# A change to a kernel

A Trainium2 kernel in Tile for eight cores. Each change is traced through the code before it is run; then its result is given, and at the end why.

## The inputs

From the reference program:

~~~python
D_MODEL = 2048
BATCH = 1
SEQ = 512
DEPTH = 1
GRID_W = 64
CTX_LEN = 256
EPS = 1e-6
N_MOD = 6
M_HEADS = 4
M_HEAD_DIM = 256
M_WIDTH = M_HEADS * M_HEAD_DIM
M_CHUNK = 64
M_GATES = 4 * M_HEADS
M_COLS = 4 * M_WIDTH + M_GATES
CV_WIDTH = D_MODEL - M_WIDTH
CV_KSIZE = 31
CV_COLS = 2 * CV_WIDTH
D_MIX = M_WIDTH + CV_WIDTH
N_COLS = M_COLS + CV_COLS
PEER_HEADS = 8
PEER_NKEYS = 128
PEER_EXPERTS = PEER_NKEYS * PEER_NKEYS
PEER_QDIM = 256
PEER_HALF = PEER_QDIM // 2
PEER_TOPK = 16
PEER_BLOCK = 128
kernel_name = 'hybrid_mlstm_conformer_peer_dit'
_drawn_inputs = setup_float32
def setup_float32(seed: int = 0) -> dict:
    key = jax.random.key(0)
    ks = jax.random.split(key, 24)
    D = D_MODEL
    def nrm(k, shape, s):
        return jax.random.normal(k, shape, jnp.float32) * s
    gate_base = jnp.concatenate([jnp.zeros((M_HEADS,), jnp.float32), jnp.linspace(3.0, 6.0, M_HEADS, dtype=jnp.float32),
                                 jnp.zeros((M_HEADS,), jnp.float32), jnp.linspace(3.0, 6.0, M_HEADS, dtype=jnp.float32)])
    return {
        'x': nrm(ks[0], (BATCH, SEQ, D), 1.0),
        'c': nrm(ks[1], (BATCH, D), 1.0),
        'ctx': nrm(ks[2], (BATCH, CTX_LEN, D), 1.0),
        'c_ctx': nrm(ks[3], (D,), 1.0),
        'w_mod': nrm(ks[4], (DEPTH, D, N_MOD * D), 0.5 * D ** -0.5),
        'b_mod': nrm(ks[5], (DEPTH, N_MOD * D), 0.02),
        'g_mix': 1.0 + nrm(ks[6], (DEPTH, D), 0.02),
        'g_ffn': 1.0 + nrm(ks[7], (DEPTH, D), 0.02),
        'w_in': nrm(ks[8], (DEPTH, D, N_COLS), D ** -0.5),
        'b_gate': gate_base + nrm(ks[9], (DEPTH, M_GATES), 0.1),
        'g_mhn': 1.0 + nrm(ks[10], (DEPTH, M_WIDTH), 0.02),
        'conv_w': nrm(ks[11], (DEPTH, CV_KSIZE, CV_WIDTH), CV_KSIZE ** -0.5),
        'conv_b': nrm(ks[12], (DEPTH, CV_WIDTH), 0.02),
        'cn_g': 1.0 + nrm(ks[13], (DEPTH, CV_WIDTH), 0.02),
        'cn_b': nrm(ks[14], (DEPTH, CV_WIDTH), 0.02),
        'w_out': nrm(ks[15], (DEPTH, D_MIX, D), D_MIX ** -0.5),
        'w_query': nrm(ks[16], (DEPTH, D, PEER_HEADS * PEER_QDIM), D ** -0.5),
        'sub_keys': nrm(ks[17], (DEPTH, 2, PEER_NKEYS, PEER_HALF), PEER_HALF ** -0.5),
        'u_emb': nrm(ks[18], (DEPTH, PEER_EXPERTS, D), D ** -0.5),
        'v_emb': nrm(ks[19], (DEPTH, PEER_EXPERTS, D), 1.0),
        'g_final': 1.0 + nrm(ks[20], (D,), 0.02),
    }
def setup_float32(seed=0):
    import zlib
    import numpy as np
    out = dict(_drawn_inputs(seed))
    spreads = {}
    factors = {'g_mix': 3.34,
     'g_mhn': 67.899,
     'conv_b': 4.159,
     'cn_g': 56.284,
     'cn_b': 60.404,
     'g_final': 23.435,
     'g_ffn': 11.752}
    for name, (base, spread) in spreads.items():
        noise = np.random.default_rng([zlib.crc32(name.encode()), seed]).standard_normal(out[name].shape)
        drawn = base * np.exp(spread * noise) if base else spread * noise
        out[name] = __import__('jax').numpy.asarray(drawn.astype(out[name].dtype))
    for name, factor in factors.items():
        out[name] = (out[name] * factor).astype(out[name].dtype)
    return out
def setup_inputs():
    return {k: jnp.asarray(v).astype(jnp.bfloat16) for k, v in setup_float32(0).items()}
~~~

## The kernel

This version passes the check below. Parts that the changes do not touch are left out, as marked.

~~~python
import ml_dtypes
import numpy as np
import concourse.bass as bass
import concourse.tile as tile
from concourse import mybir
from concourse.kernels.custom_comms.mesh import (
    tile_mesh_allgather_device,
    tile_mesh_alltoall_device,
    tile_mesh_einops_device,
)
BF = mybir.dt.bfloat16
F32 = mybir.dt.float32
U32 = mybir.dt.uint32
ACT = mybir.ActivationFunctionType
OP = mybir.AluOpType
GROUPS = [list(range(8))]
EPS = 1e-6
BIG = 1e30
POOL = 190 * 1024
ALL8 = ("core_a", "core_b", "hbm")
ET = mybir.EngineType
def input_shard_spec():
    return {
        "w_out": (None, None, ALL8),
        "w_query": (None, None, ALL8),
        "u_emb": (None, ALL8, None),
        "v_emb": (None, ALL8, None),
        "b_gate": (None, None),
    }
def tables():
    ident = np.eye(128, dtype=np.float32)
    iota = np.tile(np.arange(128, dtype=np.float32)[None, :], (128, 1))
# ... lines 33 to 42 left out
def kernel(tc: tile.TileContext, ins: dict, outs: list) -> None:
# ... lines 44 to 55 left out
    def ag(o, i, pat, stream=None, **sizes):
        tile_mesh_allgather_device(tc, o, i, pat, sizes=sizes or None, replica_groups=GROUPS, stream=stream)
    def a2a(o, i, pat, stream=None, **sizes):
        tile_mesh_alltoall_device(tc, o, i, pat, sizes=sizes or None, replica_groups=GROUPS, stream=stream)
    from contextlib import ExitStack
    with ExitStack() as es:
        cp = es.enter_context(tc.sbuf_pool(name="cp", bufs=1))
        pp = es.enter_context(tc.psum_pool(name="pp", bufs=1))
        es.enter_context(tc.manual_schedule(engines={ET.PE, ET.DVE, ET.Activation, ET.SP}))
        dp = es.enter_context(tc.tile_pool(name="dp", bufs=1, space=bass.MemoryType.DRAM))
        size_of = {BF: 2, F32: 4, U32: 4}
        holes = [(0, POOL)]
        placed = {}
        def alloc(n, top=False):
            cand = [h for h in holes if h[1] - h[0] >= n]
            assert cand, (n, holes, sorted((v[0], v[1], k) for k, v in placed.items() if v[1] > 700))
            h = cand[-1] if top else cand[0]
            holes.remove(h)
            off = h[1] - n if top else h[0]
            rest = (h[0], off) if top else (off + n, h[1])
            if rest[1] > rest[0]:
                holes.append(rest)
            holes.sort()
            return off
        def give(off, n):
            holes.append((off, off + n))
            holes.sort()
            out_ = []
            for a, b in holes:
                if out_ and out_[-1][1] == a:
                    out_[-1] = (out_[-1][0], b)
                else:
                    out_.append((a, b))
            holes[:] = out_
        def T(shape, dt, name, bufs=1, top=False, off=None):
            n = int(np.prod(shape[1:])) * size_of[dt]
            n = (n + 31) // 32 * 32
            if name not in placed:
                placed[name] = (alloc(n * bufs, top) if off is None else off, n * bufs, off is None)
            return cp.tile(shape, dt, name=name, tag=name, bufs=bufs, offset=placed[name][0])
        def free(*names):
            for x in names:
                off, n, own = placed.pop(x)
                if own:
                    give(off, n)
        def after(dma, *insts):
            for x in insts:
                tc.add_manual_dep(
                    dma.ins, x.ins.name,
                    mybir.DependencyInfo(mybir.DependencyClass.Sync, mybir.DependencyReason.SCHED_ONLY),
                    reason="keep the queues free for the exchange",
                )
        def mm(shape=(128, 512), name="mm"):
            return pp.tile(list(shape), F32, name=name, tag="mm", bufs=3)
        def sm(shape=(128, 512), name="sm"):
            return pp.tile(list(shape), F32, name=name, tag="sm", bufs=3)
        def tpb(shape, name="tp"):
            return pp.tile(list(shape), BF, name=name, tag="tp", bufs=2)
        C_GFFN, C_GMHN, C_CB, C_CG, C_CBB, C_BM, C_CW = 0, 2, 4, 5, 6, 7, 15
# ... lines 115 to 117 left out
        def ldrow(t, r0, n, src, eng):
            return eng.dma_start(out=t[r0 : r0 + n, :], in_=src.rearrange("(a p) -> a p", p=128))
        def ld256(name, src):
            w = T([128, 16, 256], BF, name)
            return w, nc.sync.dma_start(out=w[:], in_=src)
        def ld128(name, c0):
            w = T([128, 16, 128], BF, name)
            return w, nc.sync.dma_start(out=w[:], in_=w_in[:, :, bass.ds(c0, 128)])
        def mod_cols(j):
            return w_mod[:, :, bass.ds(pid * 256 + j * 2048, 256)]
# ... lines 128 to 131 left out
        ldrow(rowsD, 0, 16, ins["g_mix"][0], nc.scalar)
        placed["wm1"] = (alloc(8192, True), 8192, True)
        xt = T([128, 6, 2048], BF, "xt", top=True)
        def ldx(p, h):
            hc = slice(h * 1024, h * 1024 + 1024)
            src = ins["x"][0][(p - 1) * 256 : p * 256, hc] if p else ins["ctx"][0][:, hc]
            return nc.sync.dma_start(out=xt[:, 2 * p : 2 * p + 2, hc], in_=src.rearrange("(a p) c -> p a c", p=128))
        ldx(0, 0)
# ... lines 140 to 151 left out
        SH = T([128, 16, 4], BF, "SH")
# ... lines 153 to 160 left out
        for nm, n in (("wk", 4096), ("wvg", 4224), ("wq", 8192), ("wca", 4096), ("wcb", 4096), ("wo", 8192), ("woS", 8192)):
            placed[nm] = (alloc(n), n, True)
        ldx(1, 0)
        wk = T([128, 16, 128], BF, "wk")
        def ldwk(h):
            return nc.sync.dma_start(out=wk[:, h * 8 : h * 8 + 8, :], in_=w_in[:, h * 8 : h * 8 + 8, bass.ds(pid * 128 + 1024, 128)])
# ... lines 167 to 181 left out
        def mod_mm(w):
            ps = sm((128, 2, 4), "mod_ps")
            for a in range(2):
                for k in range(16):
                    nc.tensor.matmul(ps[:, a, :], w[:, k, a * 128 : a * 128 + 128], sil[:, :, k], start=(k == 0), stop=(k == 15))
            return ps
        def mod_own(w, bias, name, between=None):
            ps = mod_mm(w)
            if between:
                between()
            return mod_ev(ps, bias, name)
        def mod_ev(ps, bias, name):
            t = T([128, 2, 2], F32, "modt", bufs=2)
            o = T([128, 2, 2], F32, name)
            nc.vector.tensor_copy(t[:], ps[:, :, 2:4])
            nc.vector.tensor_add(o[:], ps[:, :, 0:2], t[:])
            last[0] = nc.vector.tensor_tensor(o[:], o[:], bias.unsqueeze(2).to_broadcast([128, 2, 2]), op=OP.add)
            return o
        last = [None]
        def cols_d():
            cps_d = tpb([128, 20], "colsD_ps")
            nc.tensor.transpose(cps_d[:], rowsD[:], ident[:20, :20])
            nc.vector.tensor_copy(colsD[:], cps_d[:])
# ... lines 205 to 208 left out
        def xgroup(p, kg, eng):
            i = ngrp[0] = ngrp[0] + 1
            ps = pp.tile([128, 4, 256], BF, name="xps", tag=("tp", "sm")[i % 2], bufs=(2, 3)[i % 2])
            for k in range(4):
                for a in range(2):
                    kk = kg * 4 + k
                    nc.tensor.transpose(ps[:, k, a * 128 : a * 128 + 128], xt[:, 2 * p + a, kk * 128 : kk * 128 + 128], ident[:])
            dst = xT[:, kg * 4 : kg * 4 + 4, p * 256 : p * 256 + 256]
            return nc.scalar.copy(dst, ps[:]) if eng == "a" else nc.vector.tensor_copy(dst, ps[:])
        def stat(tt, h, eng):
            hc = slice(h * 1024, h * 1024 + 1024)
            if eng == "a":
                junk = T([128, 1024], BF, "junk", top=True)
                nc.scalar.activation(junk[:], xt[:, tt, hc], ACT.Square, accum_out=ss[:, tt, h : h + 1])
            else:
                junkv = T([128, 1024], BF, "junkv", top=True)
                return nc.vector.scalar_tensor_tensor(
                    junkv[:], xt[:, tt, hc], 1.0, xt[:, tt, hc], op0=OP.mult, op1=OP.mult, accum_out=ss[:, tt, h : h + 1]
                )
# ... lines 228 to 248 left out
        GROW = (0, 64, 32, 96)
# ... lines 250 to 253 left out
        for d in range(2):
            after(nc.gpsimd.memset(selm[32 * d : 32 * d + 1, d, :], 1.0), have_sc)
        placed["wm0"] = (alloc(8192, True), 8192, True)
        w_sh1, _ = ld256("wm0", mod_cols(0))
        wg = T([128, 16, 16], BF, "wg")
# ... lines 259 to 275 left out
        def sbc(k0, k1, v, n):
            return scol[:, k0:k1, v : v + 1].to_broadcast([128, k1 - k0, n])
        def kscale(c, between=None):
            ks = slice(4 * c, 4 * c + 4)
            ts = []
            for v in (1, 0):
                t = T([128, 4, 128], F32, f"kt{v}", bufs=2)
                nc.vector.tensor_tensor(t[:], wk[:, ks, :], sbc(4 * c, 4 * c + 4, v, 128), op=OP.mult)
                nc.scalar.copy(wkS[:, v, 0, ks, :], t[:])
                ts.append((v, t))
            if between:
                between()
            for v, t in ts:
                nc.vector.tensor_tensor(wkS[:, v, 1, ks, :], t[:], wkS[:, v, 0, ks, :], op=OP.subtract)
        def kmm(c):
            for v in (1, 0):
                s0, n = (256, 512) if v == 0 else (0, 256)
                for k in range(4 * c, 4 * c + 4):
                    for i in range(2):
                        nc.tensor.matmul(kps[v][:, 0:n], wkS[:, v, i, k, :], xT[:, k, s0 : s0 + n], start=(k == 0 and i == 0), stop=(k == 15 and i == 1))
        def vscale(v, eng):
            eng.tensor_tensor(wvS[:, v, :, 0:128], wvg[:, :, 0:128], sbc(0, 16, v, 128), op=OP.mult)
            gtmp = T([128, 16, 4], F32, "gtmp", bufs=2)
            eng.tensor_tensor(gtmp[:], wvg[:, :, 128:132], sbc(0, 16, v, 4), op=OP.mult)
            eng.tensor_copy(wvS[:, v, :, 128:132], gtmp[:])
            eng.tensor_tensor(wvS[:, v, :, 132:136], gtmp[:], wvS[:, v, :, 128:132], op=OP.subtract)
        def qscale(k0, k1):
            for k in range(k0, k1):
                nc.scalar.activation(wqS[:, 0, k, :], wq[:, k, :], ACT.Copy, scale=scol[:, k, 0:1])
                nc.vector.scalar_tensor_tensor(wqS[:, 1, k, :], wq[:, k, :], scol[:, k, 0:1], wqS[:, 0, k, :], op0=OP.mult, op1=OP.subtract)
# ... lines 306 to 322 left out
        def mod_sh():
            m_sh.append(mod_own(w_sh1, colsD[:, 16:18], "m_sh1"))
# ... lines 325 to 344 left out
        def vmm(b):
            ps = vps[b] = mm((128, 3, 136), "vps")
            for j in range(3):
                tt = b * 3 + j
                for k in range(16):
                    nc.tensor.matmul(ps[:, j, :], xT[:, k, tt * 128 : tt * 128 + 128], wvS[:, int(tt < 2), k, :], start=(k == 0), stop=(k == 15))
        vmm(1)
        qscale(0, 8)
        for j in range(4):
            nc.gpsimd.tensor_copy(wgz[:, :, GROW[j] : GROW[j] + 1], wvg[:, :, 128 + j : 129 + j])
        free("kt0", "kt1", "gtmp")
        Rbc = T([128, 768], F32, "Rbc")
        Ro = T([128, 256], F32, "Ro")
        Rq = T([128, 256], F32, "Rq")
        def bcast_rows(dst_ps, col):
            nc.tensor.matmul(dst_ps, col.to_broadcast([128, 128]), identf[:], start=True, stop=True)
# ... lines 361 to 366 left out
        nc.vector.tensor_scalar(Rq[:], Ro[:], 1.0 / 16, None, op0=OP.mult)
        free("xt", "junk", "junkv", "wm1", "sg", "silf", "scall")
        KT = T([128, 2, 2, 768], BF, "KT")
        QT = T([128, 2, 2, 256], BF, "QT")
        V = T([128, 6, 257], BF, "V")
# ... lines 372 to 378 left out
        def bias_cols(w, ct, name):
            ps = sm((128, 4), "bps")
            for k in range(16):
                nc.tensor.matmul(ps[:], w[:, k, ct * 128 : ct * 128 + 128], SH[:, k, :], start=(k == 0), stop=(k == 15))
            b = T([128, 2], F32, name)
            tmp = T([128, 2], F32, "btmp", bufs=2)
            nc.vector.tensor_copy(tmp[:], ps[:, 2:4])
            nc.vector.tensor_add(b[:], ps[:, 0:2], tmp[:])
            return b
        def evac_hl(ps, n, R, bias, hi_dst, lo_dst):
            t = T([128, 512], F32, "evt", bufs=3)
            nc.vector.tensor_tensor(t[:, 0:n], ps, R, op=OP.mult)
            nc.scalar.activation(hi_dst, t[:, 0:n], ACT.Identity, bias=bias)
            nc.vector.scalar_tensor_tensor(lo_dst, t[:, 0:n], bias, hi_dst, op0=OP.add, op1=OP.subtract)
# ... lines 393 to 397 left out
        w_late[2], _ = ld256("wm2", mod_cols(2))
        k_off = placed["wkS"][0]
        KTo = T([128, 2, 768], BF, "KTo", off=k_off + 0)
        Vo = T([128, 6, 128], BF, "Vo", off=k_off + 3072)
        kb = bias_cols(wk, 0, "kb")
        for v in range(2):
            s0, n = (256, 512) if v == 0 else (0, 256)
            evac_hl(kps[v][:, 0:n], n, Rbc[:, s0 : s0 + n], kb[:, v : v + 1], KTo[:, 0, s0 : s0 + n], KTo[:, 1, s0 : s0 + n])
        nc.gpsimd.tensor_tensor(wcaS[:], wca[:], sbc(0, 16, 0, 128), op=OP.mult)
        kd = dp.tile([8, 128, 2, 768], BF, name="kd", tag="kd")
# ... lines 408 to 415 left out
        after(nc.gpsimd.memset(gt[:], 0.0), have_sh)
        irow = T([64, 768], F32, "irow", off=k_off + 4608)
        frow = T([64, 768], F32, "frow", off=k_off + 7680)
        lf = T([64, 768], F32, "lf", off=k_off + 10752)
        Bc = T([64, 768], F32, "Bc")
        after(nc.gpsimd.memset(Bc[:], 0.0), have_sh)
# ... lines 422 to 452 left out
        def qproj(ct):
            qb = bias_cols(wq, ct, f"qb{ct}")
            nc.vector.tensor_scalar(qb[:], qb[:], 1.0 / 16, None, op0=OP.mult)
            ps = mm()
            for i in range(32):
                nc.tensor.matmul(ps[:, 0:256], wqS[:, i % 2, i // 2, ct * 128 : ct * 128 + 128], xT[:, i // 2, own], start=(i == 0), stop=(i == 31))
            qst.append((ps, qb))
        def qevac(ct):
            ps, qb = qst[ct]
            evac_hl(ps[:, 0:256], 256, Rq[:], qb[:, 0:1], QT[:, 0, ct, :], QT[:, 1, ct, :])
# ... lines 463 to 472 left out
        for tt in range(6):
            v = 1 if tt < 2 else 0
            vin = nc.vector.scalar_tensor_tensor(Vo[:, tt, :], vps[tt // 3][:, tt % 3, 0:128], rt[:, tt : tt + 1], vb[:, v, :], op0=OP.mult, op1=OP.add)
        qevac(0)
        nc.scalar.activation(lf[:], lf[:], ACT.Ln, bias=1.0)
        qproj(1)
        free("wm0")
        w_late[3], d = ld256("wm3", mod_cols(3))
        after(d, vin)
# ... lines 482 to 484 left out
        vd = dp.tile([8, 128, 6, 128], BF, name="vd", tag="vd")
# ... lines 486 to 489 left out
        def scan(dst, src, o0, o1):
            nc.vector.tensor_tensor_scan(dst[0:1, :], src[0:1, :], src[0:1, :], 0.0, op0=o0, op1=o1)
            a, b = slice(0, 256), slice(256, 768)
            nc.vector.tensor_tensor_scan(
                dst[32:33, a][:, ::-1], src[32:33, a][:, ::-1], src[32:33, a][:, ::-1], 0.0, op0=o0, op1=o1
            )
            nc.vector.tensor_tensor_scan(
                dst[32:33, b][:, ::-1], src[32:33, b][:, ::-1], src[32:33, b][:, ::-1], dst[32:33, 0:1], op0=o0, op1=o1
            )
# ... lines 499 to 517 left out
        m_sh2 = mod_own(w_late[3], cols[:, C_BM + 2 : C_BM + 4], "m_sh2")
        free("wm2", "wm3")
        sh2a = T([128, 8, 2], F32, "sh2a")
        ag(sh2a[:], m_sh2[:, :, 0], "R p c -> S p R c", "a")
# ... lines 522 to 525 left out
        def taps(j0, j1):
            for j in range(j0, j1):
                nc.tensor.matmul(cps[:].rearrange("p (a b) -> p a b", a=8), diag[:, j, :], upad[:, :, j : j + 64], start=(j == 0), stop=(j == 30))
# ... lines 529 to 541 left out
        nc.scalar.activation(emx[:], ecol_ps[:], ACT.Exp, scale=-1.0)
        free("m_sh1", "wk", "wvg", "wg", "wgz", "KTo", "Vo", "gt", "frow", "lf", "Bc", "vb")
        free("irow", "Mo", "exo", "selm", "Rq", "Rbc", "wq", "wca", "wcb", "wkS", "wvS", "wqS", "wcaS", "wcbS")
        give(placed["xT"][0], placed["xT"][1])
        uT_off = alloc(64 * 1024)
        un_off = alloc(12 * 1024)
        for j in (4, 5):
# ... lines 549 to 559 left out
        def fetch(gate=None):
            i = len(uns)
            if i < 16:
                if 3 <= i < 6:
                    un = T([128, 2048], BF, f"un{i}", off=uT_off + (i + 3) * 4096)
                elif 6 <= i < 10:
                    un = T([128, 2048], BF, f"un{i}", off=uT_off + (i + 6) * 4096)
                else:
                    un = T([128, 2048], BF, "un", bufs=3, off=un_off)
                d = nc.sync.dma_start(out=un[:], in_=u_e[i * 128 : i * 128 + 128, :])
                if gate:
                    after(d, gate)
                uns.append(un)
        def fill(n, act_only=False):
            for _ in range(n):
                i = len(uts)
                if i == 16:
                    return
                un = uns[i]
                uT = T([128, 16, 128], BF, f"uT{i}", off=uT_off + i * 4096)
                for kk in range(2):
                    ps = tpb([128, 8, 128])
                    for k in range(8):
                        nc.tensor.transpose(ps[:, k, :], un[:, (kk * 8 + k) * 128 : (kk * 8 + k + 1) * 128], ident[:])
                    if kk == 0 and not act_only:
                        nc.vector.tensor_copy(uT[:, 0:8, :], ps[:])
                    else:
                        nc.scalar.copy(uT[:, kk * 8 : kk * 8 + 8, :], ps[:])
                uts.append(uT)
                if len(uts) > 10:
                    fetch()
        def oproj(ct):
            ob = bias_cols(wo, ct, f"ob{ct}")
            ps = mm()
            for k in range(16):
                nc.tensor.matmul(ps[:, 0:256], woS[:, k, ct * 128 : ct * 128 + 128], xT[:, k, own], start=(k == 0), stop=(k == 15))
            t = T([128, 512], F32, "evt", bufs=3)
            nc.vector.tensor_tensor(t[:, 0:256], ps[:, 0:256], Ro[:], op=OP.mult)
            nc.scalar.activation(so[:, ct, :], t[:, 0:256], ACT.Sigmoid, bias=ob[:, 0:1])
        W = T([128, 2, 6, 256], F32, "W", off=uT_off + 48 * 1024)
        Ssb = T([128, 6, 256], F32, "Ssb", off=uT_off + 42 * 1024)
        Pb = T([128, 2, 6, 256], BF, "Pb", off=uT_off + 36 * 1024)
        def wcalc(st):
            for d in range(2):
                if st < 2:
                    nc.scalar.activation(W[:, d, st, :], Mb[:, d, :], ACT.Exp, scale=-1.0, bias=acol[:, st, d : d + 1])
                else:
                    nc.vector.scalar_tensor_tensor(
                        W[:, d, st, :], Mb[:, d, :], acol[:, st, d : d + 1], mask[:, d, st - 2, :], op0=OP.subtract, op1=OP.max
                    )
                    nc.scalar.activation(W[:, d, st, :], W[:, d, st, :], ACT.Exp, scale=-1.0)
        for st in (2, 0, 1, 3):
            wcalc(st)
        y = T([128, 2, 512], F32, "y", off=uT_off + 60 * 1024)
        cbias = cols[:, C_CB : C_CB + 1]
        nc.scalar.activation(y[:, 0, :], cps[:], ACT.Identity, bias=cbias)
# ... lines 616 to 618 left out
        def scores_qk(st):
            ps = mm()
            i = 0
            for a, b in ((0, 0), (1, 0), (0, 1)):
                for dt in range(2):
                    nc.tensor.matmul(ps[:, 0:256], KT[:, a, dt, st * 128 : st * 128 + 128], QT[:, b, dt, :], start=(i == 0), stop=(i == 5))
                    i += 1
            nc.scalar.copy(Ssb[:, st, :], ps[:, 0:256])
        m_sc2 = mod_own(w_late[4], cols[:, C_BM + 4 : C_BM + 6], "m_sc2")
        m_ga2 = mod_own(w_late[5], cols[:, C_BM + 6 : C_BM + 8], "m_ga2")
        free("wm4", "wm5")
        gs2 = T([128, 2], F32, "gs2")
        nc.vector.scalar_tensor_tensor(gs2[:], m_sc2[:, :, 0], 1.0, cols[:, C_GFFN : C_GFFN + 2], op0=OP.add, op1=OP.mult)
# ... lines 632 to 656 left out
        def rpow(x, eps, n):
            nc.gpsimd.tensor_scalar(x, x, eps, None, op0=OP.add)
            nc.gpsimd.tensor_tensor(x, x, mhalf[:, 0:n], op=OP.pow)
        def numer(d):
            for t2 in range(2):
                ps = nps[d, t2] = mm((128, 257), "nps")
                for st in range(6):
                    nc.tensor.matmul(ps[:], Pb[:, d, st, t2 * 128 : t2 * 128 + 128], V[:, st, :], start=(st == 0), stop=(st == 5))
        def numer_ev(d):
            for t2 in range(2):
# ... lines 667 to 670 left out
                if d == 0:
                    nc.vector.tensor_scalar(hfs[t2][:], ps[:, 0:256], di, None, op0=OP.mult)
                else:
                    nc.vector.scalar_tensor_tensor(hfs[t2][:], ps[:, 0:256], di, hfs[t2][:], op0=OP.mult, op1=OP.add)
                    hj = T([128, 256], BF, "hj", bufs=2)
                    nc.scalar.activation(hj[:], hfs[t2][:], ACT.Square, accum_out=hss[:, t2 : t2 + 1])
                    rpow(hss[:, t2 : t2 + 1], 256 * EPS, 1)
        def hi_lo(src, n, name):
            hl = T([128, 2, n], BF, name)
            nc.vector.tensor_copy(hl[:, 0, :], src)
            nc.vector.tensor_tensor(hl[:, 1, :], src, hl[:, 0, :], op=OP.subtract)
            return hl
        def bcast_hl(dst_ps, hl, c):
            for i in range(2):
                nc.tensor.matmul(dst_ps, hl[:, i, c : c + 1].to_broadcast([128, 128]), ident[:], start=(i == 0), stop=(i == 1))
        def pb(d):
            for st in range(6):
                nc.vector.tensor_mul(Pb[:, d, st, :], Ssb[:, st, :], W[:, d, st, :])
# ... lines 689 to 716 left out
        g_cv = nc.vector.tensor_mul(cvT[:], y[:, 0, :], y[:, 1, :])
        placed.pop("xT")
        h2_off = placed.pop("wo")[0]
        placed.pop("woS")
        free("Ro", "evt")
        free("W", "Ssb", "Pb", "KT", "QT", "mask", "diag", "Mb", "upad")
        ag(cvall[:], cvT[:], "R p t -> S p R t", "c")
        fill(1, act_only=True)
        hT_ps = pp.tile([128, 2, 256], BF, name="hT_ps", tag="mm", bufs=3)
# ... lines 726 to 748 left out
        nc.vector.tensor_copy(skT[:], sk_ps[:])
        free("dinv", "hss", "hf0", "hf1", "hj", "hn", "mT")
        free("V", "so")
        ops_ = [mm(name="x1_ps") for _ in range(2)]
        def oproj_mm(ct, k0, k1):
            for kt in range(k0, k1):
                rhs = cvall[:, kt, :] if kt < 8 else mall[:, (kt - 8) // 2 * 2 : (kt - 8) // 2 * 2 + 2, kt % 2, :]
                nc.tensor.matmul(ops_[ct][:], wout[:, (kt + 8) % 16, ct * 128 : ct * 128 + 128], rhs, start=(kt == 0), stop=(kt == 15))
        fill(2)
# ... lines 758 to 760 left out
        sq2_ps = sm((128, 2, 4), "sq2_ps")
        h2 = T([128, 2, 8, 512], BF, "h2", off=h2_off)
        sqs, x1gs = [], []
        for ct in range(2):
            oproj_mm(ct, 8, 16)
            nc.vector.scalar_tensor_tensor(x1T[:, ct, :], ops_[ct][:], m_ga1[:, ct, 0:1], xd[:, ct, :], op0=OP.mult, op1=OP.add)
            sq = T([128, 512], BF, "sq", bufs=2)
            x1g = T([128, 512], BF, "h2o", bufs=2)
            if ct:
                nc.scalar.activation(sq[:], x1T[:, ct, :], ACT.Square)
            g_x1 = nc.scalar.activation(x1g[:], x1T[:, ct, :], ACT.Copy, scale=gs2[:, ct : ct + 1])
            if not ct:
                nc.scalar.activation(sq[:], x1T[:, ct, :], ACT.Square)
                ag(h2[:, ct, :, :], x1g[:], "R p t -> S p R t", f"h{ct}")
            sqs.append(sq)
            x1gs.append(x1g)
        for ct in range(2):
            for tt in range(4):
                nc.tensor.matmul(sq2_ps[:, ct, tt : tt + 1], sqs[ct][:, tt * 128 : tt * 128 + 128], ones_b[:], start=True, stop=True)
        sqo = T([128, 8], F32, "sqo")
        nc.vector.tensor_copy(sqo[:], sq2_ps[:].rearrange("p a b -> p (a b)"))
        sqa = T([128, 16, 4], F32, "sqa")
        ag(sqa[:].rearrange("p (r c) t -> p r (c t)", r=8), sqo[:], "R p f -> S p R f", "h")
        ag(h2[:, 1, :, :], x1gs[1][:], "R p t -> S p R t", "h1")
        for _ in range(3):
            fetch(g_x1)
        fill(2)
        sh2h = hi_lo(sh2a[:].rearrange("p r c -> p (r c)"), 16, "sh2h")
        qb_ps = sm((128, 2, 2), "qb_ps")
        for q in range(2):
            for k in range(16):
                nc.tensor.matmul(qb_ps[:, q, :], wq2[:, k, q * 128 : q * 128 + 128], sh2h[:, :, k], start=(k == 0), stop=(k == 15))
        qbt = T([128, 2, 2], F32, "qbt")
        qb = T([128, 2], F32, "qb")
        nc.vector.tensor_copy(qbt[:], qb_ps[:])
        nc.vector.tensor_add(qb[:], qbt[:, :, 0], qbt[:, :, 1])
        free("yb", "y", "csto", "csta", "cst", "crs", "cvT", "xo")
        ga2 = T([128, 256], F32, "ga2")
        x1o = T([128, 4, 256], F32, "x1o")
        x1t = T([128, 4, 256], F32, "x1t")
        gao = T([16, 256], F32, "gao")
        def x1_exchange():
            for tt in range(4):
                ps = sm((128, 256), "x1ps")
                for ct in range(2):
                    nc.tensor.transpose(ps[:, ct * 128 : ct * 128 + 128], x1T[:, ct, tt * 128 : tt * 128 + 128], identf[:])
                if tt < 3:
                    nc.scalar.copy(x1t[:, tt, :], ps[:])
            return ps
        def x1_exchange2(ps):
            nc.scalar.copy(x1t[:, 3, :], ps[:])
            ga_ps = sm((16, 2, 128), "ga_ps")
            for a in range(2):
                nc.tensor.matmul(ga_ps[:, a, :], m_ga2[:, a, 0:1].to_broadcast([128, 16]), identf[:], start=True, stop=True)
            nc.scalar.copy(gao[:], ga_ps[:].rearrange("p a b -> p (a b)"))
            a2a(x1o[:], x1t[:], "R (S t) a f -> S (R t) a f", "c")
            ag(ga2[:], gao[:], "R t f -> S (R t) f", "c")
        r2 = T([128, 4], F32, "r2")
        nc.vector.tensor_reduce(r2[:], sqa[:].rearrange("p r t -> p t r"), axis=mybir.AxisListType.X, op=OP.add)
        rpow(r2[:], 2048 * EPS, 4)
        r2h = hi_lo(r2[:], 4, "r2h")
        x1ps3 = x1_exchange()
        r2_ps = sm((128, 4, 128), "r2_ps")
        for tt in range(4):
            bcast_hl(r2_ps[:, tt, :], r2h, tt)
        R2 = T([128, 512], F32, "R2")
        nc.vector.tensor_copy(R2[:], r2_ps[:].rearrange("p a b -> p (a b)"))
        free("xd", "wout", "mall", "cvall")
        gact = T([128, 16, 512], BF, "gact")
        G = [T([128, 8, 16, 16], BF, f"G{tt}") for tt in range(4)]
        def h2k(j):
            return h2[:, j // 8, j % 8, :]
        def kof(j):
            return (j % 8) * 2 + j // 8
        qT = T([128, 2, 512], BF, "qT")
        qps = [mm(name="qps"), mm(name="qps")]
        def qmm(j):
            for q in (1, 0):
                nc.tensor.matmul(qps[q][:], wq2[:, kof(j), q * 128 : q * 128 + 128], h2k(j), start=(j == 0), stop=(j == 15))
        def hscale(j):
            t = T([128, 512], F32, "h2t" if j % 4 < 3 else "h2u", bufs=3 if j % 4 < 3 else 1)
            (nc.gpsimd if j % 4 == 3 else nc.vector).tensor_tensor(t[:], h2k(j), R2[:], op=OP.mult)
            nc.scalar.activation(h2k(j), t[:], ACT.Identity, bias=sh2a[:, j % 8, j // 8 : j // 8 + 1])
        s4 = T([128, 4, 2, 128], F32, "s4")
        def scores(tt):
            ps = sm((128, 2, 128), "s_ps")
            for q in range(2):
                nc.tensor.matmul(ps[:, q, :], qT[:, q, tt * 128 : tt * 128 + 128], skT[:, q, :], start=True, stop=True)
            nc.scalar.copy(s4[:, tt, :, :], ps[:])
        for j in range(16):
            qmm(j)
        for j in range(13):
            hscale(j)
        for q in (1, 0):
            t = T([128, 512], F32, "h2t", bufs=3)
            nc.vector.tensor_tensor(t[:], qps[q][:], R2[:], op=OP.mult)
            nc.scalar.activation(qT[:, q, :], t[:], ACT.Identity, bias=qb[:, q : q + 1])
        scores(0)
        for j in range(13, 16):
            hscale(j)
        free("wq2", "h2t", "h2u", "h2o", "sq", "x1T")
        iota = T([128, 128], BF, "iota")
        nc.gpsimd.dma_start(out=iota[:], in_=t_iota[:, :])
        blk = T([128, 128], F32, "blk")
        nc.sync.dma_start(out=blk[:], in_=t_blk[:, :])
        gfb = T([128, 256], BF, "gfb")
        gsrc = ins["g_final"][:].rearrange("(g f) -> g f", g=8)
        for g in range(8):
            nc.sync.dma_start(out=gfb[g * 16 : g * 16 + 16, :], in_=gsrc[g : g + 1, :].to_broadcast([16, 256]))
        for nm, n in (("Q", 8192), ("Qr", 8192), ("Ew", 4096), ("P1", 4096)):
            placed[nm] = (alloc(n), n, True)
        st_ = {}
        def topk(tt):
            s = s4[:, tt, :, :]
            top = T([128, 2, 16], F32, "top", bufs=2)
            sw = T([128, 2, 128], F32, "sw", bufs=2)
            for q in (1, 0):
                nc.vector.max(out=top[:, q, 0:8], in_=s[:, q, :])
                nc.vector.match_replace(out=sw[:, q, :], in_to_replace=top[:, q, 0:8], in_values=s[:, q, :], imm_value=-BIG)
                nc.vector.max(out=top[:, q, 8:16], in_=sw[:, q, :])
            nm = T([128, 2], F32, "nm", bufs=2)
            nc.vector.tensor_scalar(nm[:], top[:, :, 0], -1.0, None, op0=OP.mult)
            E = T([128, 128], BF, "E", bufs=2)
            nc.scalar.activation(E[:], s[:, 1, :], ACT.Exp, bias=nm[:, 1:2])
            w1 = T([128, 16], F32, "w1", bufs=2)
            nc.scalar.activation(w1[:], top[:, 0, :], ACT.Exp, bias=nm[:, 0:1])
            cand = T([128, 16, 16], F32, "cand", bufs=2)
            t2b = top[:, 1, :].unsqueeze(1).to_broadcast([128, 16, 16])
            nc.vector.tensor_tensor(cand[:], top[:, 0, :].unsqueeze(2).to_broadcast([128, 16, 16]), t2b, op=OP.add)
            best = T([128, 16], F32, "best", bufs=2)
            cw = T([128, 256], F32, "cw", bufs=2)
            cf = cand[:].rearrange("p a b -> p (a b)")
            nc.vector.max(out=best[:, 0:8], in_=cf)
            nc.vector.match_replace(out=cw[:], in_to_replace=best[:, 0:8], in_values=cf, imm_value=-BIG)
            nc.vector.max(out=best[:, 8:16], in_=cw[:])
            nmx = T([128, 1], F32, "nmx", bufs=2)
            nc.vector.tensor_scalar(nmx[:], best[:, 0:1], -1.0, None, op0=OP.mult)
            Z = T([128, 1], F32, "Z", bufs=2)
            ej = T([128, 16], F32, "ej", bufs=2)
            nc.scalar.activation(ej[:], best[:], ACT.Exp, bias=nmx[:], accum_out=Z[:])
            ix = T([128, 16], U32, "ix", bufs=2)
            for e in range(2):
                nc.vector.max_index(out=ix[:, e * 8 : e * 8 + 8], in_max=top[:, 0, e * 8 : e * 8 + 8], in_values=s[:, 0, :])
            ixf = T([128, 16], F32, "ixf", bufs=2)
            nc.vector.tensor_copy(ixf[:], ix[:])
            thr = T([128, 16], F32, "thr", bufs=2)
            nc.vector.tensor_scalar(cw[:], cf, best[:, 15:16], BIG, op0=OP.is_lt, op1=OP.mult)
            cw3 = cw[:].rearrange("p (a b) -> p a b", a=16)
            nc.vector.tensor_tensor(cw3, cw3, t2b, op=OP.add)
            nc.vector.tensor_reduce(thr[:], cw3, axis=mybir.AxisListType.X, op=OP.min)
            nc.vector.reciprocal(Z[:], Z[:])
            w1b = T([128, 16], BF, "w1b", bufs=2)
            nc.vector.tensor_scalar(w1b[:], w1[:], Z[:], None, op0=OP.mult)
            Ew = T([128, 16, 128], BF, "Ew")
            nc.gpsimd.tensor_tensor(
                Ew[:], E[:].unsqueeze(1).to_broadcast([128, 16, 128]), w1b[:].unsqueeze(2).to_broadcast([128, 16, 128]), op=OP.mult
            )
            Q = T([128, 16, 128], BF, "Q", bufs=2)
            nc.vector.tensor_tensor(
                Q[:], s[:, 1, :].unsqueeze(1).to_broadcast([128, 16, 128]), thr[:].unsqueeze(2).to_broadcast([128, 16, 128]), op=OP.is_ge
            )
            nc.vector.tensor_tensor(Q[:], Q[:], Ew[:], op=OP.mult)
            Qr = T([128, 16, 128], BF, "Qr", bufs=2)
            a2a(Qr[:], Q[:], "R (S t) a j -> S (R a) t j", "q")
            st_[tt] = [ixf, Qr]
        def index_exchange(tt):
            scT_ps = sm((16, 128), "scT_ps")
            nc.tensor.transpose(scT_ps[:], st_[tt][0][:], identf[:])
            scT = T([16, 128], BF, "scT", bufs=2)
            nc.scalar.copy(scT[:], scT_ps[:])
            sr = T([128, 16], BF, "sr", bufs=2)
            a2a(sr[:], scT[:].rearrange("p (s t) -> p s t", s=8), "R a S t -> S (R a) t", "q")
            st_[tt].append(sr)
        def onehot(tt):
            P1 = T([128, 16, 128], BF, "P1")
            nc.vector.tensor_tensor(
                P1[:], iota[:].unsqueeze(1).to_broadcast([128, 16, 128]), st_[tt][2][:].unsqueeze(2).to_broadcast([128, 16, 128]), op=OP.is_equal
            )
            st_[tt].append(P1)
        def gates_out(tt):
            _, Qr, _, P1 = st_[tt]
            Gs = T([128, 8, 16, 16], BF, "Gs")
            for g in range(4):
                ps = sm((128, 4, 128), "g_ps")
                for u in range(4):
                    nc.tensor.matmul(ps[:, u, :], Qr[:, g * 4 + u, :], P1[:, g * 4 + u, :], start=True, stop=True)
                dst = Gs[:, :, :, g * 4 : g * 4 + 4].rearrange("p s i t -> p (s i) t")
                src = ps[:].rearrange("p t i -> p i t")
                if g % 2:
                    nc.vector.tensor_copy(dst, src)
                else:
                    nc.scalar.copy(dst, src)
            a2a(G[tt][:].rearrange("p r i t -> p r (i t)"), Gs[:].rearrange("p s i t -> p s (i t)"), "R p S f -> S p R f", "g")
        v_e = ins["v_emb"][0].rearrange("(i p) d -> p i d", p=128)
        vts = {}
        def ffn1(i):
            fill(1, act_only=True)
            ps = mm()
            for j in range(16):
                nc.tensor.matmul(ps[:], uts[i][:, kof(j), :], h2k(j), start=(j == 0), stop=(j == 15))
            g = nc.scalar.activation(gact[:, i, :], ps[:], ACT.Gelu)
            while len(uns) == 16 and len(vts) < V_AT.get(i, 0):
                ldv(g)
        V_AT = {5: 2, 7: 4, 9: 6, 10: 8, 11: 10, 12: 12, 13: 14, 15: 16}
        def ldv(gate):
            a = len(vts)
            v2 = T([128, 2, 2048], BF, f"v{a}", off=uT_off + a * 4096)
            after(nc.sync.dma_start(out=v2[:], in_=v_e[:, a : a + 2, :]), gate)
            vts[a], vts[a + 1] = v2[:, 0, :], v2[:, 1, :]
        topk(0)
        acts = {}
        def make_act(tt, groups):
            if tt not in acts:
                acts[tt] = T([128, 16, 128], BF, "act", bufs=2, off=un_off)
            for g in groups:
                gi = slice(4 * g, 4 * g + 4)
                nc.vector.tensor_tensor(
                    acts[tt][:, gi, :].rearrange("p i (r t) -> p i r t", r=8),
                    gact[:, gi, tt * 128 : tt * 128 + 128].rearrange("p i (r t) -> p i r t", r=8),
                    G[tt][:, :, gi, :].rearrange("p r i t -> p i r t"), op=OP.mult,
                )
        plan = {
            0: [lambda: x1_exchange2(x1ps3), lambda: free("x1t", "gao"), lambda: scores(1)],
            1: [lambda: index_exchange(0), lambda: topk(1), lambda: scores(2)], 2: [lambda: scores(3)], 3: [lambda: onehot(0)],
            4: [lambda: gates_out(0), lambda: index_exchange(1), lambda: topk(2)], 6: [lambda: onehot(1)],
            7: [lambda: gates_out(1), lambda: index_exchange(2), lambda: topk(3)], 9: [lambda: onehot(2)],
            10: [lambda: gates_out(2), lambda: index_exchange(3)], 12: [lambda: onehot(3)], 13: [lambda: gates_out(3), lambda: make_act(0, range(2))],
            14: [lambda: make_act(0, (2,))], 15: [lambda: make_act(0, (3,))],
        }
        for i in range(16):
            ffn1(i)
            for f in plan.get(i, ()):
                f()
        free("qT", "s4", "sw", "cand", "cw", "Q", "Ew", "h2")
        give(h2_off, 16 * 1024)
        fin = {}
        def finish(tt):
            rs = fin[tt]
            yf = T([128, 256], F32, "yf", bufs=2)
            nc.vector.tensor_mul(yf[:], rs[:], ga2[:])
            nc.vector.tensor_add(yf[:], yf[:], x1o[:, tt, :])
            fss = T([128, 1], F32, "fss", bufs=2)
            fj = T([128, 256], BF, "fj", bufs=2)
            nc.vector.scalar_tensor_tensor(fj[:], yf[:], 1.0, yf[:], op0=OP.mult, op1=OP.mult, accum_out=fss[:])
            fps = sm((128, 1), "fps")
            nc.tensor.matmul(fps[:], blk[:], fss[:], start=True, stop=True)
            fr = T([128, 1], F32, "fr", bufs=2)
            nc.vector.tensor_scalar(fr[:], fps[:], 1.0 / 2048, EPS, op0=OP.mult, op1=OP.add)
            nc.gpsimd.tensor_tensor(fr[:], fr[:], mhalf[:, 0:1], op=OP.pow)
            ob = T([128, 256], BF, "obf", bufs=2)
            nc.vector.scalar_tensor_tensor(ob[:], yf[:], fr[:], gfb[:], op0=OP.mult, op1=OP.mult)
            oa = T([128, 2048], BF, "oa", bufs=2)
            ag(oa[:].rearrange("p (g f) -> p g f", g=8), ob[:], "R (g t) f -> S (R t) g f", "o", t=16)
            nc.sync.dma_start(out=out[tt * 128 : tt * 128 + 128, :], in_=oa[:])
        for tt in range(4):
            rs = T([128, 256], BF, "rs", bufs=2)
            for c in range(4):
                po = T([128, 2, 256], BF, "po", bufs=4)
                ps = mm()
                for i in range(16):
                    nc.tensor.matmul(ps[:], acts[tt][:, i, :], vts[i][:, c * 512 : c * 512 + 512], start=(i == 0), stop=(i == 15))
                pof = po[:].rearrange("p a b -> p (a b)")
                nc.scalar.copy(pof, ps[:])
                tile_mesh_einops_device(
                    tc, rs[c * 32 : c * 32 + 32, :], po[:], reduce="R (S t) g f -> S (g t) f", op=OP.add,
                    replica_groups=GROUPS, stream=f"r{c % 2}",
                )
                if c == 1 and tt < 3:
                    make_act(tt + 1, range(4))
                if c == 2 and tt:
                    finish(tt - 1)
            fin[tt] = rs
        finish(3)
~~~

## The check

Each version is built for the chip and then run in the instruction-level simulator with its race detector on. The run must end, and the outputs must be finite and agree with the reference within bounds. A version can fail by a data race, a semaphore race, a deadlock, NaN or inf, wrong values, a read of memory that it has not written, or a refusal by the build. The simulator fills memory that was never written with NaN and refuses most reads of bytes that still belong to an earlier tile. Tile gives a tile its slot at its first write; tiles of one tag take their slots in the order in which the code first writes them, while other ready work may be reordered; a deadlock over slots is found when the kernel is built.

## Change 1, to the kernel above

~~~diff
--- before.py
+++ after.py
@@ -961,10 +961,10 @@
             g = nc.scalar.activation(gact[:, i, :], ps[:], ACT.Gelu)
             while len(uns) == 16 and len(vts) < V_AT.get(i, 0):
                 ldv(g)
-        V_AT = {5: 2, 7: 4, 9: 6, 10: 8, 11: 10, 12: 12, 13: 14, 15: 16}
+        V_AT = {6: 2, 7: 4, 8: 6, 9: 8, 10: 10, 12: 14, 13: 16}
         def ldv(gate):
-            a = len(vts)
-            v2 = T([128, 2, 2048], BF, f"v{a}", off=uT_off + a * 4096)
+            a = (0, 2, 4, 6, 8, 14, 10, 12)[len(vts) // 2]
+            v2 = T([128, 2, 2048], BF, f"v{a}", off=placed["Q"][0] if a == 14 else uT_off + a * 4096)
             after(nc.sync.dma_start(out=v2[:], in_=v_e[:, a : a + 2, :]), gate)
             vts[a], vts[a + 1] = v2[:, 0, :], v2[:, 1, :]
         topk(0)
@@ -983,9 +983,9 @@
             0: [lambda: x1_exchange2(x1ps3), lambda: free("x1t", "gao"), lambda: scores(1)],
             1: [lambda: index_exchange(0), lambda: topk(1), lambda: scores(2)], 2: [lambda: scores(3)], 3: [lambda: onehot(0)],
             4: [lambda: gates_out(0), lambda: index_exchange(1), lambda: topk(2)], 6: [lambda: onehot(1)],
-            7: [lambda: gates_out(1), lambda: index_exchange(2), lambda: topk(3)], 9: [lambda: onehot(2)],
-            10: [lambda: gates_out(2), lambda: index_exchange(3)], 12: [lambda: onehot(3)], 13: [lambda: gates_out(3), lambda: make_act(0, range(2))],
-            14: [lambda: make_act(0, (2,))], 15: [lambda: make_act(0, (3,))],
+            7: [lambda: gates_out(1), lambda: index_exchange(2), lambda: topk(3)], 9: [lambda: index_exchange(3), lambda: onehot(2)],
+            10: [lambda: gates_out(2), lambda: make_act(0, range(2))], 11: [lambda: onehot(3), lambda: make_act(0, (2,))], 13: [lambda: gates_out(3)],
+            15: [lambda: make_act(0, (3,))],
         }
         for i in range(16):
             ffn1(i)
~~~

### Trace

1. Hunks in order.
   - `V_AT` becomes `{6: 2, 7: 4, 8: 6, 9: 8, 10: 10, 12: 14, 13: 16}`.
   - `ldv` loads pairs in the order 0, 2, 4, 6, 8, 14, 10, 12. Pair 14 goes to `placed["Q"][0]`, the others to `uT_off + a * 4096`.
   - `plan`: `index_exchange(3)` moves from trip 10 to 9, `make_act(0, range(2))` from 13 to 10, `make_act(0, (2,))` from 14 to 11, `onehot(3)` from 12 to 11. `gates_out(3)` stays at 13 and group 3 at 15.

2. Counts in `ldv`. At trip 6 `len(uns)` is still 15, so nothing is loaded; trip 7 runs twice: `len(vts)//2` = 0 gives a=0, then a=2; trips 8 to 10 give 4, 6, 8. Trip 12 runs twice (10 to 12 to 14): a=14, then a=10. Trip 13 gives index 7, a=12. All keys 0..15 exist. If `len(uns) == 16` is late, the `while` catches up. Closed.

3. Do the loads overwrite live `uT` tiles? Pair 8 at trip 10 covers uT8 and uT9, last read in `ffn1(9)`. Pair 10 at trip 12 covers 10 and 11, already read. Pair 12 at trip 13 covers 12 and 13, and follows that trip's matmuls with `after(..., g)`. Pair 14 no longer touches uT14 and uT15. Closed.

4. Does pair 14 fit in Q? `v2` is 2*2048*2 = 8192 bytes; Q reserves 8192, two slots of 16*128*2 = 4096. Its last writer is `topk(3)` at trip 7, its last reader `a2a(Qr[:], Q[:], ...)`. The load is written at trip 12, so it follows both in program order and waits for them. `placed["Q"]` still exists then. At load time the place is sound.

5. Is `acts[0]` at `un_off` too early at trip 10? It overlays the `un` ring. The printed `fill(1)`, `fill(2)`, `fill(2)` give at least five `uts` before `ffn1(0)`; eleven more by `ffn1(10)` make 16. Every `un` transpose therefore precedes the first write of `act`.

6. Are the inputs of `make_act` there? Groups 0 and 1 read gact 0..7 at trip 10; group 2 reads 8..11 after `ffn1(11)`; group 3 reads 12..15 at trip 15. G[0] was sent at trip 4. All are written earlier in program order.

7. Single-slot P1: `onehot(2)` at 9, its reader `gates_out(2)` at 10, `onehot(3)` at 11, its reader at 13. `sr` has two slots: `sr(3)` at trip 9 replaces `sr(1)`, read by `onehot(1)` at 6. `st_[3]` becomes ixf, Qr, sr, P1 in that order. Closed.

8. Who owns Q's bytes after the loop? The unchanged line `free("qT", "s4", "sw", "cand", "cw", "Q", "Ew", "h2")` pops Q with `own` True and calls `give(off, 8192)`. `v14` was entered in `placed` with own False and reserves nothing. So the allocator's hole list contains 8192 bytes that `vts[14]` and `vts[15]` still occupy, read at i = 14 and 15 of every final chunk up to tt=3, c=3.

9. Does a tail tile land there? `T` calls `alloc(n * bufs)`, taking the lowest hole that fits. New names: rs 1024, po 4096, yf 2048, fss 64, fj 1024, fr 64, obf 1024, oa 8192, altogether 17536 bytes. The h2 hole holds 16384, so it alone cannot take all. Other freed pieces (qT 2048, s4 4096, sw, cand and cw 2048 each, Ew 4096) can absorb small ones, but oa needs 8192 together: Q or h2, or a merged hole. The base addresses depend on left-out allocations, so a hit is not proved. Q was placed first-fit just after wq2 was freed, while h2 stands at the old `wo` place above wk, wvg, wq, wca and wcb; Q below h2 is plausible, and there rs, po or oa would take it.

10. What would a hit do? If rs or po lands on v14, the first write waits for v14's release, after the last matmul of tt=3. Those matmuls need `mm` slots, three of them, emptied by `nc.scalar.copy(pof, ps[:])`, which needs po, whose four slots empty through the reduction into rs. That is a cycle. If oa lands there, the gather of `finish(0)` waits for tt=3, and `obf` with two slots stalls `finish(2)`; whether that closes a cycle depends on exchange queueing inside left-out helpers.

11. Weighing: scheduling moves, `act` overlay and uT reuse all close. The one open fault is Q's hole handed out while v14 is live. It does not produce wrong data, since slot release orders the write; it would be a slot cycle found at build. The placement is unproved but likely, so a deadlock is forecast.

Verdict before the run: it deadlocks (chance of passing: 36 in 100).

### Result

The version deadlocked.

~~~text
concourse.bass_interp.DeadlockException: Deadlock detected!
Tile act_3189 (needed by I-3190, InstTensorTensor from kernel.py::977) is waiting for a slot of tag 'act' (without tag= or offset=, a tile's tag is its name) of pool 'cp' (bufs=2); all of that tag's slots are held by act_2896, act_3083.
Tile po_3031 (needed by I-3049, InstTensorCopy from kernel.py::1023) is waiting for a slot of tag 'po' (without tag= or offset=, a tile's tag is its name) of pool 'cp' (bufs=4); live tiles on the bytes of that tag's free slots: v14_2938.
Tile mm_3114 (needed by I-3115, InstMatmult from kernel.py::1021) is waiting for a slot of tag 'mm' (without tag= or offset=, a tile's tag is its name) of pool 'pp' (bufs=3); all of that tag's slots are held by mm_3032, mm_3058, mm_3089.
If the tiles on a line above must be live at the same time, raise bufs= for their tag or give some of them another tag.
If tiles on the same bytes must be live at the same time, give one of them other bytes, for example with offset= or a larger ring window.
Core 0, ins I-3052, InstRemoteDMABroadcastHostgenTriggerAnt from custom_comms/mesh.py::135 deadlocked waiting for instruction I-3049, InstTensorCopy from kernel.py::1023 to complete in instruction I-3052
Core 0, ins I-3055, InstRemoteDMABroadcastHostgenTriggerAnt from custom_comms/mesh.py::144 deadlocked waiting for instruction I-3049, InstTensorCopy from kernel.py::1023 to complete in instruction I-3055
Core 0, ins I-3055, InstRemoteDMABroadcastHostgenTriggerAnt from custom_comms/mesh.py::144 deadlocked waiting for instruction I-3052, InstRemoteDMABroadcastHostgenTriggerAnt from custom_comms/mesh.py::135 to complete in instruction I-3055
Core 0, ins I-3056, InstRemoteWaitInc from custom_comms/mesh.py::156 deadlocked waiting for instruction I-3055, InstRemoteDMABroadcastHostgenTriggerAnt from custom_comms/mesh.py::144 to complete in instruction I-3056
[cut]
~~~

## Trying a fix

Steps 8 to 10 found it: po_3031 waits on bytes held by v14_2938, because the `free(...)` line returns Q's 8192 bytes while `vts[14]` and `vts[15]` still need them. The repair must keep Q reserved and still leave `oa` 8192 bytes together.

~~~diff
--- before.py
+++ after.py
@@ -992,6 +992,7 @@
             for f in plan.get(i, ()):
                 f()
-        free("qT", "s4", "sw", "cand", "cw", "Q", "Ew", "h2")
+        free("qT", "s4", "sw", "cand", "cw", "Ew", "h2")
         give(h2_off, 16 * 1024)
+        placed["oa"] = (alloc(8192), 8192, True)
         fin = {}
         def finish(tt):
~~~

With Q kept in `placed`, no tail tile can lie on v14, so `po` is free to drain the matmuls. Space was the new risk: 9344 bytes of small tiles could split the 16384 of h2 before `oa` is placed. Reserving `oa` first removes that: h2 leaves 8192 and the pieces of s4, Ew, sw, cand and cw take the rest. What remains is a second fault hidden behind the deadlock, such as a race in the moved exchanges. Chance of passing: 87 in 100.

The patched version passed the check.

The run confirms that the two lines together end the deadlock on every check made; the patched version was not run on a chip. Keeping Q cures the fault and gives up only its 8192 bytes for tail tiles. This run does not show that the `oa` reservation is needed. "h2 leaves 8192" is a guess: `alloc(8192)` takes the lowest hole that fits, and left-out allocations decide which.

## Why change 1 failed

The allocator in `T` decides the case: a tile given `off=` is recorded as not owned, so its bytes stay reserved only as long as the reservation that it lies in. Before the change the same `free` line was sound, because the last pair lay at `uT_off + a * 4096`, in a block that the printed lines never give back, and Q's own last reader came before the tail.

On a chip. The build stops while the instructions are being ordered, so no program exists and nothing reaches a chip.

The trace in hindsight. The forecast was right, and steps 8 and 10 decided it. Step 9 rested on left-out allocations: "Q below h2 is plausible" was a guess. The result settles that `po` met v14, but not where h2 lies. The doubts about `rs` and `oa` landing there are not shown by the message; the patched version no longer frees Q, so neither can be given those bytes.

To carry over. When a change puts a tile with a fixed `off=` into another name's reserved bytes, find every later `free` or `give` of that name and check that it comes after the new tile's last read, that no tile allocated afterwards can be placed there, or that a tile placed there can wait for that last read without the read depending on it. A later tile on live bytes waits for their last use; it is a deadlock when that use in turn needs the waiting tile, as the matmuls that read `v14` need `po`, or is held up behind that tile's write, as in a fixed engine order.
